# A change to a kernel

A Trainium2 kernel in Tile. Each change is traced through the code before it is run; then its result is given, and at the end why.

## The inputs

From the reference program:

~~~python
D_MODEL = 2048
BATCH = 1
SEQ = 256
DEPTH = 1
DEC_BATCH = 8
DEC_SEQ = 8
PAST_LEN = 2048
PAGE_SIZE = 128
RET_WIDTH = D_MODEL // 2
SGU_WIDTH = D_MODEL - RET_WIDTH
RET_HEADS = 8
RET_DK = RET_WIDTH // RET_HEADS
RET_DV = RET_WIDTH // RET_HEADS
SGU_GROUPS = 8
SGU_CH = SGU_WIDTH // SGU_GROUPS
CHUNK = 128
D_FF = 4 * D_MODEL
IN_WIDTH = 4 * RET_WIDTH + 2 * SGU_WIDTH
ROPE_THETA = 10000.0
EPS = 1e-6
kernel_name = "hybrid_retention_sgu_decoder_step"
_drawn_inputs = setup_inputs
def setup_inputs(seed: int = 0) -> dict:
    key = jax.random.key(seed)
    ks = jax.random.split(key, 24)
    f32 = jnp.float32
    nrm = lambda k, shape, s: jax.random.normal(k, shape, f32) * s
    return {
        "x_prompt": nrm(ks[0], (BATCH, SEQ, D_MODEL), 1.0),
        "x_sample": nrm(ks[1], (DEC_BATCH, DEC_SEQ, D_MODEL), 1.0),
        "state_ret": nrm(ks[2], (DEPTH, DEC_BATCH, RET_HEADS, RET_DK, RET_DV), 0.1),
        "c_prompt": nrm(ks[3], (BATCH, D_MODEL), 1.0),
        "c_sample": nrm(ks[4], (DEC_BATCH, D_MODEL), 1.0),
        "w_ada": nrm(ks[5], (DEPTH, D_MODEL, 6 * D_MODEL), D_MODEL ** -0.5),
        "b_ada": nrm(ks[6], (DEPTH, 6 * D_MODEL), 0.02),
        "g_pre_mix": 1.0 + nrm(ks[7], (DEPTH, D_MODEL), 0.02),
        "g_post_mix": 1.0 + nrm(ks[8], (DEPTH, D_MODEL), 0.02),
        "g_pre_ffn": 1.0 + nrm(ks[9], (DEPTH, D_MODEL), 0.02),
        "g_post_ffn": 1.0 + nrm(ks[10], (DEPTH, D_MODEL), 0.02),
        "w_in": nrm(ks[11], (DEPTH, D_MODEL, IN_WIDTH), D_MODEL ** -0.5),
        "w_s": nrm(ks[12], (DEPTH, SGU_GROUPS, CHUNK, CHUNK), 0.5 * CHUNK ** -0.5),
        "b_s": 1.0 + nrm(ks[13], (DEPTH, SGU_GROUPS, CHUNK), 0.02),
        "ln_g": 1.0 + nrm(ks[14], (DEPTH, SGU_WIDTH), 0.02),
        "ln_b": nrm(ks[15], (DEPTH, SGU_WIDTH), 0.02),
        "w_o": nrm(ks[16], (DEPTH, RET_WIDTH + SGU_WIDTH, D_MODEL), (RET_WIDTH + SGU_WIDTH) ** -0.5),
        "w_ff1": nrm(ks[17], (DEPTH, D_MODEL, D_FF), D_MODEL ** -0.5),
        "w_ff2": nrm(ks[18], (DEPTH, D_FF, D_MODEL), D_FF ** -0.5),
    }
def setup_inputs(seed=0):
    import zlib
    import numpy as np
    out = dict(_drawn_inputs(seed))
    spreads = {}
    factors = {'g_post_mix': 15.0,
     'g_pre_ffn': 54.34,
     'g_post_ffn': 81.103,
     'b_s': 61.833,
     'ln_g': 24.243,
     'ln_b': 23.996}
    for name, (base, spread) in spreads.items():
        noise = np.random.default_rng([zlib.crc32(name.encode()), seed]).standard_normal(out[name].shape)
        drawn = base * np.exp(spread * noise) if base else spread * noise
        out[name] = __import__('jax').numpy.asarray(drawn.astype(out[name].dtype))
    for name, factor in factors.items():
        out[name] = (out[name] * factor).astype(out[name].dtype)
    return out
~~~

## The kernel

This version passes the check below.

~~~python
from contextlib import ExitStack
import numpy as np
import concourse.bass as bass
from concourse import mybir
from concourse._compat import with_exitstack
F32 = mybir.dt.float32
F32R = mybir.dt.float32r
AF = mybir.ActivationFunctionType
ALU = mybir.AluOpType
P = 128
D = 2048
KB = D // P
TP = 256
NB = 8
NS = 8
TS = NB * NS
T = TP + TS
H = 8
DK = 128
PAST = 2048
FF = 4 * D
NC_FF = 4
EPS = 1e-6
NSLOT = 104
NRAW = 4
NHALF = 3
EXTRA_LAST = 16
EXTRA_G = 1
EXTRA_O = 1
GATE_AT = 17
WL_POOL = 3
NPOOL = 4
NY_G = 4
CHUNKS = [1, 1, 2, 4, 8]
N_ORDER = [40 + i for i in range(8)]
for _h in range(8):
    N_ORDER += [_h, 8 + _h, 16 + _h]
U_ORDER = [32 + i for i in range(8)]
U_EARLY = True
if U_EARLY:
    N_ORDER += U_ORDER
    G_ORDER = [24 + i for i in range(8)]
else:
    G_ORDER = U_ORDER + [24 + i for i in range(8)]
ZT = len(N_ORDER)
def _per_piece(ci):
    return 8 if ci == 0 else 16 // CHUNKS[ci]
def _w_in_pieces():
    out, k0 = [], 0
    for ci, kc in enumerate(CHUNKS):
        nt = _per_piece(ci)
        for q in range(0, ZT, nt):
            out.append((list(range(k0, k0 + kc)), N_ORDER[q : q + nt]))
        k0 += kc
    return out + [(list(range(KB)), [t]) for t in G_ORDER]
def _ada_groups():
    pre, k0 = [], 0
    for kc in CHUNKS:
        if kc == 1:
            pre.append([KB + k0, k0])
        else:
            pre += [[KB + k, KB + k + 1, k, k + 1] for k in range(k0, k0 + kc, 2)]
        k0 += kc
    gt1 = [[2 * KB + 4 * q + j for j in range(4)] for q in range(4)]
    ffn = [[4 * KB + k, 4 * KB + k + 1, 3 * KB + k, 3 * KB + k + 1] for k in range(0, KB, 2)]
    gt2 = [[5 * KB + 4 * q + j for j in range(4)] for q in range(4)]
    return pre, gt1, ffn, gt2
@with_exitstack
def hybrid_step(ctx: ExitStack, tc, A, O):
    nc = tc.nc
    slots = ctx.enter_context(tc.tile_pool(name="slots", bufs=NSLOT))
    wp = ctx.enter_context(tc.tile_pool(name="wp", bufs=2))
    cp = ctx.enter_context(tc.tile_pool(name="cp", bufs=1))
    tp = ctx.enter_context(tc.tile_pool(name="tp", bufs=4))
    ps_acc = ctx.enter_context(tc.tile_pool(name="ps_acc", bufs=4, space=bass.MemoryType.PSUM))
    ps_ada = ctx.enter_context(tc.tile_pool(name="ps_ada", bufs=1, space=bass.MemoryType.PSUM))
    ps_sm = ctx.enter_context(tc.tile_pool(name="ps_sm", bufs=3, space=bass.MemoryType.PSUM))
    uid = [0]
    def nm(s):
        uid[0] += 1
        return f"{s}_{uid[0]}"
    def slot(s="z", dt=F32, shape=(P, T)):
        return slots.tile(list(shape), dt, tag="slot", name=nm(s))
    def small(s="sm"):
        return ps_sm.tile([P, 512], F32, tag="sm", name=nm(s))
    V, S, G, PE = nc.vector, nc.scalar, nc.gpsimd, nc.tensor
    def tt(out, a, b, op, eng=None):
        (eng or V).tensor_tensor(out=out, in0=a, in1=b, op=op)
    def sam(t):
        return t[:, TP:T].rearrange("p (b s) -> p b s", b=NB)
    def smod(m, f):
        return m[:, f, 1:9].unsqueeze(2).broadcast_to([P, NB, NS])
    eps = cp.tile([P, 1], F32, name="eps")
    V.memset(eps, EPS)
    cT = cp.tile([P, KB, 9], F32, name="cT")
    S.dma_start(cT, A["c"])
    csil = cp.tile([P, KB, 32], F32, name="csil")
    V.memset(csil, 0.0)
    S.activation(csil[:, :, 0:9], cT, AF.Silu)
    warm = cp.tile([P, 1], F32, name="warm")
    S.activation(warm, csil[:, 0, 0:1], AF.Abs_reciprocal_sqrt, bias=eps)
    vec = cp.tile([P, 160], F32, name="vec")
    S.dma_start(vec, A["vec"])
    cst = cp.tile([P, A["cst"].shape[1]], F32, name="cst")
    S.dma_start(cst, A["cst"])
    ident = cst[:, 0:128]
    ones = cst[:, 128:256]
    sel = cst[:, 384:416]
    sdec = cst[:, 272:288]
    crs = cst[:, 288:352].rearrange("p (h s) -> p h s", h=H)
    bm = cst[:, 352:384].rearrange("p (q b) -> p q b", q=4)
    bada = vec[:, 0:96]
    gvec = [vec[:, 96 + 16 * i : 112 + 16 * i] for i in range(4)]
    b1 = cp.tile([P, 96], F32, name="b1")
    V.tensor_scalar_add(b1, bada, 1.0)
    A1, SH1, G1, A2, SH2, G2 = [
        cp.tile([P, KB, 9], F32, name=n) for n in ("A1", "SH1", "G1", "A2", "SH2", "G2")
    ]
    mods = [SH1, A1, G1, SH2, A2, G2]
    def rsqrt_(out, var, n):
        y, a = [slot("rq") if n == T else tp.tile([P, n], F32, tag=f"rq{n}", name=nm("rq")) for _ in range(2)]
        S.activation(y, var, AF.Abs_reciprocal_sqrt, bias=eps)
        V.scalar_tensor_tensor(out=a, in0=y, scalar=-0.5, in1=y, op0=ALU.mult, op1=ALU.mult)
        V.scalar_tensor_tensor(out=a, in0=var, scalar=EPS, in1=a, op0=ALU.add, op1=ALU.mult)
        V.scalar_tensor_tensor(out=out, in0=a, scalar=1.5, in1=y, op0=ALU.add, op1=ALU.mult)
    def mean_part(pm, q, first, last):
        PE.matmul(pm[:, :T], ones, q, start=first, stop=last)
    def mean_rsqrt(parts, pm=None):
        if pm is None:
            pm = small("pm")
            for i, q in enumerate(parts):
                mean_part(pm, q, i == 0, i == len(parts) - 1)
        r = slot("r")
        rsqrt_(r, pm[:, :T], T)
        return r
    ada_piece = [0]
    def ada_group(feats):
        ncol = P * len(feats)
        nk = 2048 // ncol
        acc = None
        for pc in range(KB // nk):
            w = wp.tile([P, 2048], F32, tag="raw", bufs=NRAW, name=nm("adaw"))
            nc.sync.dma_start(w, A["w_ada"][ada_piece[0]])
            ada_piece[0] += 1
            if acc is None:
                acc = ps_ada.tile([P, 512], F32, tag="ada", name=nm("ada"))
            for k in range(nk):
                kb = pc * nk + k
                j = kb % 4
                PE.matmul(
                    acc[32 * j : 32 * j + 32, :ncol],
                    csil[:, kb, :],
                    w[:, k * ncol : (k + 1) * ncol],
                    start=kb < 4,
                    stop=kb >= KB - 4,
                    tile_position=(0, 32 * j),
                )
            if pc == KB // nk - 1:
                nf = len(feats)
                part = wp.tile([P, 512], F32, tag="part", name=nm("part"))
                V.transpose(part[:, :ncol], acc[:, :ncol])
                pv = part[:, :ncol].rearrange("p (i q r) -> p i q r", i=nf, q=4)
                pt = small("adaT")
                for q in range(4):
                    PE.matmul(pt[32 * q : 32 * q + 32, : 9 * nf], sel, pv[:, :, q, 0:9], start=True, stop=True, tile_position=(0, 32 * q))
                for i, f in enumerate(feats):
                    six, kb = f // KB, f % KB
                    src = pt[:, 9 * i : 9 * i + 9]
                    dst = mods[six][:, kb, :]
                    if six in (0, 3):
                        V.tensor_scalar(dst, src, bada[:, f : f + 1], None, op0=ALU.add)
                    else:
                        sc = (b1 if six in (1, 4) else bada)[:, f : f + 1]
                        gi = {1: 0, 2: 1, 4: 2, 5: 3}[six]
                        V.tensor_scalar(dst, src, sc, gvec[gi][:, kb : kb + 1], op0=ALU.add, op1=ALU.mult)
            yield
    def ada_seq(groups):
        for g in groups:
            yield from ada_group(g)
    def steps(it, n):
        for _ in range(n):
            next(it, None)
    def load_w(src, ncol=KB, eng=None):
        w = wp.tile([P, 2048], F32, tag="raw", bufs=NRAW, name=nm("raw"))
        nc.sync.dma_start(w[:, : P * ncol], src)
        blocks = []
        for c0 in range(0, ncol, 8):
            n = P * min(8, ncol - c0)
            wh = wp.tile([P, 1024], F32R, tag="wh", bufs=NHALF, name=nm("wh"))
            wl = wp.tile([P, 1024], F32R, tag="wl", bufs=NHALF, name=nm("wl"))
            r = w[:, P * c0 : P * c0 + n]
            S.copy(wh[:, :n], r)
            tt(wl[:, :n], r, wh[:, :n].bitcast(F32), ALU.subtract, eng)
            for i in range(0, n, P):
                blocks.append((wh[:, i : i + P], wl[:, i : i + P]))
        return blocks
    def mm3(acc, w, a, start, stop):
        wh, wl = w
        ah, al = a
        PE.matmul(acc[:, :T], wh, ah, start=start, stop=False)
        PE.matmul(acc[:, :T], wh, al, start=False, stop=False)
        PE.matmul(acc[:, :T], wl, ah, start=False, stop=stop)
    def new_acc():
        return ps_acc.tile([P, 512], F32, tag="acc", name=nm("acc"))
    def split(src, eng=None):
        hi, lo = slot("hi", F32R), slot("lo", F32R)
        S.copy(hi, src)
        tt(lo, src, hi.bitcast(F32), ALU.subtract, eng)
        return hi, lo
    def modulate(xt, r, Am, Sm, f, eng=None):
        t = slot("mt")
        V.scalar_tensor_tensor(out=t[:, :TP], in0=xt[:, :TP], scalar=Am[:, f, 0:1], in1=r[:, :TP], op0=ALU.mult, op1=ALU.mult)
        eng = eng or G
        tt(t[:, TP:], xt[:, TP:], r[:, TP:], ALU.mult, eng)
        tt(sam(t), sam(t), smod(Am, f), ALU.mult, eng)
        tt(sam(t), sam(t), smod(Sm, f), ALU.add, eng)
        hi, lo = slot("hi", F32R), slot("lo", F32R)
        S.activation(hi[:, :TP], t[:, :TP], AF.Identity, bias=Sm[:, f, 0:1])
        S.copy(hi[:, TP:], t[:, TP:])
        hb = hi.bitcast(F32)
        V.scalar_tensor_tensor(out=lo[:, :TP], in0=t[:, :TP], scalar=Sm[:, f, 0:1], in1=hb[:, :TP], op0=ALU.add, op1=ALU.subtract)
        tt(lo[:, TP:], t[:, TP:], hb[:, TP:], ALU.subtract)
        return hi, lo
    k0s = [sum(CHUNKS[:i]) for i in range(len(CHUNKS))]
    g_pre, g_gt1, g_ffn, g_gt2 = _ada_groups()
    ada_a, ada_b = ada_seq(g_pre), ada_seq(g_gt1 + g_ffn)
    ada_c = ada_seq(g_gt2)
    x = [slot("x") for _ in range(KB)]
    for i in range(KB):
        (G if i % 3 == 2 else nc.sync).dma_start(x[i], A["x"][i])
    sqx = []
    for i in range(KB):
        sq = slot("sq")
        if i % 2 == 0:
            S.activation(sq, x[i], AF.Square)
            sqx.append(sq)
        else:
            tt(sq, x[i], x[i], ALU.mult)
            tt(sqx[-1], sqx[-1], sq, ALU.add)
            if i % 4 == 3:
                tt(sqx[-2], sqx[-2], sqx[-1], ALU.add)
                sqx.pop()
    r1 = mean_rsqrt(sqx)
    steps(ada_a, 2 * CHUNKS[0])
    gateT = [None] * 8
    rope = {}
    sg = {}
    def sgu_loads():
        def ld(n, cols, src, rows=P):
            t = slot(n)
            nc.sync.dma_start(t[:rows, :cols], src)
            return t
        sg["lng"] = [ld("lng", 256, A["ln_g"][j].partition_broadcast(P)) for j in range(4)]
        sg["lnb"] = [ld("lnb", 256, A["ln_b"][j].partition_broadcast(P)) for j in range(4)]
        sg["tri"] = ld("tri", 192, A["tri"])
        sg["ws"] = [ld("ws", 256, A["w_s"][j]) for j in range(4)]
        sg["wss"] = [ld("wss", 256, A["w_ss"][j], TS) for j in range(2)]
        sg["bs"] = [ld("bs", 256, A["b_s"][j].partition_broadcast(P)) for j in range(4)]
        for n in ("cos", "sin"):
            rope[n] = ld(n, T, A[n])
    def sgu(vs):
        lng, lnb, tri = sg["lng"], sg["lnb"], sg["tri"]
        for j in range(4):
            w = sg["ws"][j][:, :256].rearrange("p (g t) -> p g t", g=2)
            tt(w, w, tri[:, :P].unsqueeze(1).broadcast_to([P, 2, P]), ALU.mult, G)
        for j in range(2):
            w = sg["wss"][j][:TS, :256].rearrange("p (g t) -> p g t", g=4)
            tt(w, w, tri[:TS, P : P + TS].unsqueeze(1).broadcast_to([TS, 4, TS]), ALU.mult, G)
        for j in range(8):
            S.activation(vs[j], vs[j], AF.Gelu_apprx_tanh)
        rows = [P, P, TS]
        gv = [[slot("gv") for _ in range(4)] for _ in range(3)]
        st = [tp.tile([P, 4, 6], F32, tag="st", name=nm("st")) for _ in range(3)]
        mv = cp.tile([P, 3, 2], F32, name="sgu_mv")
        V.memset(mv, 1.0)
        rs = cp.tile([P, 3], F32, name="sgu_rs")
        for t in range(3):
            n = rows[t]
            for j in range(4):
                pt = small("gvT")
                for e in range(2):
                    PE.transpose(pt[:n, P * e : P * (e + 1)], vs[2 * j + e][:, P * t : P * t + n], ident)
                S.copy(gv[t][j][:n, :256], pt[:n, :256])
                V.bn_stats(st[t][:n, j, :], gv[t][j][:n, :256])
            V.bn_aggr(mv[:n, t, :], st[t][:n])
        rsqrt_(rs, mv[:, :, 1], 3)
        for t in (2, 0, 1):
            n = rows[t]
            for j in range(4):
                g = gv[t][j][:n, :256]
                V.tensor_scalar(g, g, mv[:n, t, 0:1], rs[:n, t : t + 1], op0=ALU.subtract, op1=ALU.mult)
                tt(g, g, lng[j][:n, :256], ALU.mult, G)
                tt(g, g, lnb[j][:n, :256], ALU.add, G)
                if t == 2:
                    nc.sync.dma_start(O["v"][j], g)
        sg["gv"] = gv
    def sgu_gate():
        gv = sg.pop("gv")
        for j in range(4):
            ws, wss, bs = sg["ws"][j], sg["wss"][j // 2], sg["bs"][j]
            for e in range(2):
                pg = small("gate")
                cs = slice(P * e, P * (e + 1))
                for t in range(2):
                    PE.matmul(pg[:, P * t : P * (t + 1)], gv[t][j][:, cs], ws[:, cs], start=True, stop=True)
                PE.matmul(pg[:, TP:T], gv[2][j][:TS, cs], wss[:TS, TS * (2 * (j % 2) + e) : TS * (2 * (j % 2) + e + 1)], start=True, stop=True)
                gt = slot("gate")
                tt(gt[:, :TP].rearrange("p (c t) -> p c t", c=2), pg[:, :TP].rearrange("p (c t) -> p c t", c=2),
                   bs[:, cs].unsqueeze(1).broadcast_to([P, 2, P]), ALU.add)
                tt(sam(gt), pg[:, TP:T].rearrange("p (b s) -> p b s", b=NB),
                   bs[:, P * e : P * e + NS].unsqueeze(1).broadcast_to([P, NB, NS]), ALU.add)
                gateT[2 * j + e] = gt
    def rot(q):
        sw = slot("sw")
        S.copy(sw[0:64, :], q[64:128, :])
        S.copy(sw[64:128, :], q[0:64, :])
        tt(q, q, rope["cos"], ALU.mult)
        tt(sw, sw, rope["sin"], ALU.mult)
        tt(q, q, sw, ALU.add)
    oT = [None] * 8
    q_pad = [cp.tile([P, 272], F32, name=f"q_pad{i}") for i in range(2)]
    s_pad = [cp.tile([P, P], F32, name=f"s_pad{i}") for i in range(2)]
    for t in q_pad + s_pad:
        G.memset(t, 0.0)
    def ijs(a):
        return a.rearrange("p (i j s) -> p i j s", i=2, j=4)
    def rows_ijs(a):
        return a.rearrange("p (j c) -> p j c", j=4)[:, :, 0:16].rearrange("p j (i s) -> p i j s", i=2)
    def ret_pair(qkv, pr, o, mv):
        kts, vts = slot("kts"), slot("vts")
        os_ = slot("os")
        s0s, qs = [], []
        for e in range(2):
            h = 2 * pr + e
            q, k, v = qkv[e]
            rot(q)
            rot(k)
            s0 = [slot("s0") for _ in range(4)]
            for i in range(4):
                nc.sync.dma_start(s0[i][:, :256], A["s0"][h, i])
            dm = slot("dm")
            nc.sync.dma_start(dm, A["dmask"][h])
            rw = slice(64 * e, 64 * e + 64)
            c0 = TP if e == 0 else TP - 64
            nr = 64 if e == 0 else 128
            pv = small("pv")
            for t in range(2):
                PE.transpose(pv[:, P * t : P * (t + 1)], v[:, P * t : P * (t + 1)], ident)
            PE.transpose(pv[:nr, 256:384], v[:, c0:T], ident)
            vt = slot("vt")
            V.tensor_copy(vt[:, :256], pv[:, :256])
            V.tensor_copy(vts[rw, :128], pv[rw, 256:384])
            pk = small("pk")
            for t in range(2):
                PE.transpose(pk[:, P * t : P * (t + 1)], k[:, P * t : P * (t + 1)], ident)
            PE.transpose(pk[:nr, 256:384], k[:, c0:T], ident)
            kt = slot("kt")
            for t in range(2):
                S.activation(kt[:, P * t : P * (t + 1)], pk[:, P * t : P * (t + 1)], AF.Copy, scale=sdec[:, 2 * h + t : 2 * h + t + 1])
            S.copy(kts[rw, :128], pk[rw, 256:384])
            sc = small("sc")
            PE.matmul(sc[:, 0:256], k[:, 0:128], q[:, 0:256], start=True, stop=True)
            PE.matmul(sc[:, 256:384], k[:, 128:256], q[:, 128:256], start=True, stop=True)
            PE.matmul(sc[:nr, 384:448], k[:, c0:T], q[:, TP:T], start=True, stop=True)
            sT, sT1, sp = slot("sT"), slot("sT1"), s_pad[pr % 2]
            tt(sT[:, :256], sc[:, :256], dm[:, :256], ALU.mult)
            tt(sT1[:, :128], sc[:, 256:384], dm[:, :128], ALU.mult)
            tt(rows_ijs(sp[rw, :]), ijs(sc[rw, 384:448]), ijs(dm[rw, TP:T]), ALU.mult)
            qp = q_pad[e]
            tt(qp[:].rearrange("p (i r) -> p i r", i=2)[:, :, 0:128].rearrange("p i (j c) -> p i j c", j=4)[:, :, :, 0:8],
               ijs(q[:, TP:T]), crs[:, h, :].unsqueeze(1).unsqueeze(1).broadcast_to([P, 2, 4, NS]), ALU.mult)
            po = small("po")
            PE.matmul(po[:, 0:128], sT[:, 0:128], vt[:, 0:128], start=True, stop=True)
            PE.matmul(po[:, 128:256], sT[:, 128:256], vt[:, 0:128], start=True, stop=False)
            PE.matmul(po[:, 128:256], sT1[:, 0:128], vt[:, 128:256], start=False, stop=True)
            PE.matmul(po[:, 256:384], sp[rw, :], vts[rw, :128], start=True, stop=False)
            for i in range(2):
                for j in range(4):
                    b = 4 * i + j
                    PE.matmul(po[32 * j : 32 * j + 32, 256:384], qp[:, 128 * i + 32 * j : 128 * i + 32 * j + 32],
                              s0[b // 2][:, P * (b % 2) : P * (b % 2) + P], start=False, stop=i == 1, tile_position=(0, 32 * j))
            later.append((h, kt, vt))
            o[h] = slot("o")
            S.copy(o[h][:, :256], po[:, :256])
            S.copy(os_[:, P * e : P * (e + 1)], po[:, 256:384])
            s6 = tp.tile([P, 3, 6], F32, tag="st6", name=nm("st6"))
            m_ = mv[:, h % 4]
            for t in range(2):
                V.bn_stats(s6[:, t, :], o[h][:, P * t : P * (t + 1)])
                V.bn_aggr(m_[:, t, :], s6[:, t, :])
            V.bn_stats(s6[:, 2, :], os_[:, P * e : P * (e + 1)])
            V.bn_aggr(m_[:, 2, :], s6[:, 2, :])
            s0s.append(s0)
        for i in range(4):
            ve = slot("ve")
            tt(ve[:, :256].rearrange("p (b e) -> p b e", b=2), vts[:, :128].unsqueeze(1).broadcast_to([P, 2, P]),
               bm[:, pr, 2 * i : 2 * i + 2].unsqueeze(2).broadcast_to([P, 2, P]), ALU.mult, G)
            pns = [small("pn") for _ in range(2)]
            for e in range(2):
                rw = slice(64 * e, 64 * e + 64)
                PE.matmul(pns[e][:, :256], kts[rw, :128], ve[rw, :256], start=True, stop=True)
            for e in range(2):
                h = 2 * pr + e
                g8 = float((1.0 - 2.0 ** (-5.0 - h)) ** NS)
                sb = s0s[e][i][:, :256]
                V.scalar_tensor_tensor(out=sb, in0=sb, scalar=g8, in1=pns[e][:, :256], op0=ALU.mult, op1=ALU.add)
                nc.sync.dma_start(O["ss"][h, i], sb)
        return os_
    later = []
    def prompt_state():
        h, kt, vt = later.pop(0)
        pp = small("pp")
        for t in range(2):
            PE.matmul(pp[:, :P], kt[:, P * t : P * (t + 1)], vt[:, P * t : P * (t + 1)], start=t == 0, stop=t == 1)
        st = slot("stp")
        S.copy(st[:, :P], pp[:, :P])
        nc.sync.dma_start(O["sp"][h], st[:, :P])
    def ret_norm(hs, o, oss, mv):
        rs = tp.tile([P, 12], F32, tag="rs12", name=nm("rs12"))
        rsqrt_(rs, mv[:].rearrange("p h t c -> p (h t) c")[:, :, 1], 12)
        for h in hs:
            os_ = oss[(h % 4) // 2]
            pt = small("oT")
            for t in range(3):
                src = o[h][:, P * t : P * (t + 1)] if t < 2 else os_[:, P * (h % 2) : P * (h % 2) + P]
                i = 3 * (h % 4) + t
                V.tensor_scalar(src, src, mv[:, h % 4, t, 0:1], rs[:, i : i + 1], op0=ALU.subtract, op1=ALU.mult)
                PE.transpose(pt[:, P * t : P * (t + 1)], src, ident)
            ot = slot("oT")
            S.copy(ot[:, :TP], pt[:, :TP])
            V.tensor_copy(ijs(ot[:, TP:]), rows_ijs(pt[:, 256:384]))
            oT[h] = ot
    z = {}
    hx = []
    pend = {"o": {}, "oss": [], "mv": None}
    mix = [None] * KB
    def mix_u(j, src):
        a = slot("act")
        S.activation(a, src, AF.Gelu_apprx_tanh)
        tt(a, a, gateT[j], ALU.mult)
        mix[8 + j] = split(a)
    def mix_g(j, src):
        a = slot("act")
        S.activation(a, src, AF.Silu)
        tt(a, a, oT[j], ALU.mult)
        mix[j] = split(a)
    def after_tile(ti):
        if ti == 7:
            sgu([z.pop(t) for t in N_ORDER[:8]])
        elif ti == GATE_AT:
            sgu_gate()
        elif ti >= 32:
            mix_u(ti - 32, z.pop(N_ORDER[ti]))
        elif ti > 7 and (ti - 8) % 6 == 5:
            pr = (ti - 8) // 6
            qkv = [[z.pop(c * 8 + 2 * pr + e) for c in range(3)] for e in range(2)]
            if pr % 2 == 0:
                pend["o"], pend["oss"] = {}, []
                pend["mv"] = tp.tile([P, 4, 3, 2], F32, tag="mv", bufs=2, name=nm("mv"))
            pend["oss"].append(ret_pair(qkv, pr, pend["o"], pend["mv"]))
            if pr % 2 == 1:
                ret_norm([2 * pr - 2, 2 * pr - 1, 2 * pr, 2 * pr + 1], pend["o"], pend["oss"], pend["mv"])
    pieces = _w_in_pieces()
    offs = [0]
    for ks, ts_ in pieces:
        offs.append(offs[-1] + P * P * len(ks) * len(ts_))
    def w_in_piece(i):
        ks, ts_ = pieces[i]
        n = len(ks) * len(ts_)
        return load_w(A["w_in"][offs[i] : offs[i + 1]].rearrange("(p c) -> p c", p=P), n, G if i < WL_POOL else V)
    piece = 0
    for ci, kc in enumerate(CHUNKS):
        k0 = k0s[ci]
        last = ci == len(CHUNKS) - 1
        for k in range(k0, k0 + kc):
            hx.append(modulate(x[k], r1, A1, SH1, k, V if ci == 0 else G))
        if last:
            sgu_loads()
        nt = _per_piece(ci)
        npc = -(-ZT // nt)
        extra = 2 * CHUNKS[ci + 1] if not last else EXTRA_LAST
        done = 0
        for g in range(npc):
            w = w_in_piece(piece)
            piece += 1
            want = extra * (g + 1) // npc
            steps(ada_b if last else ada_a, want - done)
            done = want
            for t in range(min(nt, ZT - g * nt)):
                ti = g * nt + t
                f = N_ORDER[ti]
                acc = new_acc()
                for k in range(kc):
                    mm3(acc, w[t * kc + k], hx[k0 + k], k == 0, k == kc - 1)
                if ci == 0:
                    z[f] = slot("z")
                    if ti % 3 == 2:
                        V.tensor_copy(z[f], acc[:, :T])
                    else:
                        S.copy(z[f], acc[:, :T])
                elif kc == 1 and ti % 2 == 0:
                    tmp = slot("zt")
                    S.copy(tmp, acc[:, :T])
                    tt(z[f], z[f], tmp, ALU.add, G)
                else:
                    tt(z[f], z[f], acc[:, :T], ALU.add)
                if last:
                    after_tile(ti)
    for gi, f in enumerate(G_ORDER):
        w = w_in_piece(piece)
        piece += 1
        steps(ada_b, EXTRA_G)
        acc = new_acc()
        for k in range(KB):
            mm3(acc, w[k], hx[k], k == 0, k == KB - 1)
        (mix_u if f >= 32 else mix_g)(f % 8, acc[:, :T])
    def project(name, base, n, act, order, first4, extra, done, w0=None):
        m = 0
        while m < n:
            if m == 0 and first4:
                accs = [new_acc() for _ in range(4)]
                for pc in range(4):
                    w = w0 if w0 and pc == 0 else load_w(A[name][base + pc])
                    extra()
                    for kk in range(4):
                        k = order[4 * pc + kk]
                        for i in range(4):
                            mm3(accs[i], w[4 * kk + i], act[k], pc == 0 and kk == 0, pc == 3 and kk == 3)
                for i in range(4):
                    done(i, accs[i])
                m = 4
                continue
            w = load_w(A[name][base + m])
            extra()
            acc = new_acc()
            for i in range(KB):
                k = order[i]
                mm3(acc, w[k], act[k], i == 0, i == KB - 1)
            done(m, acc)
            m += 1
    xs = [None] * KB
    gm = [None] * KB
    sums = {}
    def add_sq(key, src, final):
        sq = slot("sq")
        S.activation(sq, src, AF.Square)
        if key not in sums:
            sums[key] = [sq]
        elif final:
            sums[key].append(sq)
        else:
            tt(sums[key][0], sums[key][0], sq, ALU.add, G)
    def scale_by(src, Gm, f):
        t = slot("gm")
        V.tensor_scalar(t[:, :TP], src[:, :TP], Gm[:, f, 0:1], None, op0=ALU.mult)
        tt(sam(t), src[:, TP:T].rearrange("p (b s) -> p b s", b=NB), smod(Gm, f), ALU.mult)
        return t
    def done_o(m, acc):
        add_sq("m", acc[:, :T], m == KB - 1)
        gm[m] = scale_by(acc, G1, m)
        xs[m] = slot("x")
        nc.sync.dma_start(xs[m], A["x"][m])
    ks_o = list(range(8, 16)) + list(range(8))
    nat = list(range(KB))
    project("w_o", 0, KB, mix, ks_o, True, lambda: steps(ada_b, EXTRA_O), done_o)
    w0 = load_w(A["w_ff1"][0])
    rm = mean_rsqrt(sums["m"])
    x1 = xs
    pm1 = small("pm")
    for f in list(range(KB - NPOOL, KB)) + list(range(KB - NPOOL)):
        e = V if f < KB - NPOOL else G
        tt(gm[f], gm[f], rm, ALU.mult, e)
        tt(xs[f], xs[f], gm[f], ALU.add, e)
        if e is G:
            tt(gm[f], x1[f], x1[f], ALU.mult, G)
        else:
            S.activation(gm[f], x1[f], AF.Square)
            if f % 4 == 3:
                steps(ada_b, 1)
            if f % 3 == 2:
                for _ in range(2):
                    prompt_state()
    while later:
        prompt_state()
    for f in range(KB):
        mean_part(pm1, gm[f], f == 0, f == KB - 1)
    r2 = mean_rsqrt(None, pm1)
    steps(ada_b, 100)
    h2 = [modulate(x1[f], r2, A2, SH2, f) for f in range(KB)]
    facc = [None] * KB
    for c in range(NC_FF):
        act = [None] * KB
        def done_1(m, acc):
            rl, a = slot("rl"), slot("a")
            S.activation(rl, acc[:, :T], AF.Relu)
            tt(a, rl, rl, ALU.mult, G)
            act[m] = split(a)
        project("w_ff1", 16 * c, KB, h2, nat, c == 0, lambda: steps(ada_c, 1) if c < 2 else None, done_1, w0 if c == 0 else None)
        def done_2(m, acc):
            if c == 0:
                facc[m] = slot("f")
                S.copy(facc[m], acc[:, :T])
                return
            tt(facc[m], facc[m], acc[:, :T], ALU.add)
            if c == NC_FF - 1:
                add_sq("f", facc[m], m == KB - 1)
                facc[m] = scale_by(facc[m], G2, m)
        project("w_ff2", 16 * c, KB, act, nat, False, lambda: None, done_2)
    rf = mean_rsqrt(sums["f"])
    for f in list(range(KB - NY_G, KB)) + list(range(KB - NY_G)):
        e = G if f >= KB - NY_G else V
        tt(facc[f], facc[f], rf, ALU.mult, e)
        tt(facc[f], facc[f], x1[f], ALU.add, e)
        (S if f % 2 else nc.sync).dma_start(O["y"][f], facc[f])
def _consts():
    f4 = np.float32
    inv = f4(1.0) / (10000.0 ** (np.arange(0, DK, 2) / DK)).astype(f4)
    pos = np.concatenate([np.arange(TP), np.tile(PAST + np.arange(NS), NB)]).astype(f4)
    ang = (inv[:, None] * pos[None, :]).astype(f4)
    cos = np.concatenate([np.cos(ang)] * 2, 0).astype(f4)
    sin = np.concatenate([-np.sin(ang), np.sin(ang)], 0).astype(f4)
    gam = 1.0 - 2.0 ** (-5.0 - np.arange(H, dtype=np.float64))
    sc = DK ** -0.5
    dm = np.zeros((H, P, T))
    m, n = np.arange(P)[:, None], np.arange(TP)[None, :]
    sb, ss = np.divmod(np.arange(TS), NS)
    same = (sb[:, None] == sb[None, :]) & (ss[None, :] >= ss[:, None])
    for h in range(H):
        dm[h, :, :TP] = np.where(n >= m, gam[h] ** np.maximum(n - m, 0), 0.0) * sc
        blk = np.where(same, gam[h] ** np.maximum(ss[None, :] - ss[:, None], 0), 0.0) * sc
        dm[h, :TS, TP:] = blk
        dm[h, TS:, TP:] = blk
    cst = np.zeros((P, 416))
    cst[:, 0:128] = np.eye(P)
    cst[:, 128:256] = 1.0 / D
    cst[:, 384:416] = np.tile(np.eye(32), (4, 1))
    for h in range(H):
        for t in range(2):
            cst[:, 272 + 2 * h + t] = gam[h] ** (TP - 1 - (P * t + np.arange(P))) * sc
        cst[:, 288 + 8 * h : 296 + 8 * h] = gam[h] ** (np.arange(NS) + 1.0)
    for pr in range(4):
        for b in range(NB):
            for e in range(2):
                col = np.where(sb == b, gam[2 * pr + e] ** (NS - 1.0 - ss), 0.0) * sc
                cst[64 * e : 64 * e + 64, 352 + 8 * pr + b] = col
    tri = np.zeros((P, 192))
    tri[:, :P] = np.arange(P)[None, :] >= np.arange(P)[:, None]
    tri[:TS, P:] = same
    return {"cos": cos, "sin": sin, "dmask": dm.astype(f4), "cst": cst.astype(f4), "tri": tri.astype(f4)}
def _layout(i):
    g = {k: np.asarray(v) for k, v in i.items()}
    f = np.ascontiguousarray
    r = _consts()
    x = np.concatenate([g["x_prompt"].reshape(TP, D), g["x_sample"].reshape(TS, D)], 0)
    r["x"] = f(x.T).reshape(KB, P, T)
    c = np.concatenate([g["c_prompt"].reshape(1, D), g["c_sample"].reshape(NB, D)], 0)
    r["c"] = f(c.T.reshape(KB, P, 9).transpose(1, 0, 2))
    vecs = [g["b_ada"], g["g_pre_mix"], g["g_post_mix"], g["g_pre_ffn"], g["g_post_ffn"]]
    r["vec"] = f(np.concatenate([v.reshape(-1, P) for v in vecs], 0).T)
    r["ln_g"] = f(g["ln_g"].reshape(4, 256))
    r["ln_b"] = f(g["ln_b"].reshape(4, 256))
    ws = g["w_s"][0]
    r["w_s"] = f(ws.transpose(2, 0, 1).reshape(P, 4, 256).transpose(1, 0, 2))
    wss = np.tile(ws[:, :NS, :NS].transpose(2, 0, 1), (NB, 1, NB))
    r["w_ss"] = f(wss.reshape(TS, 2, 256).transpose(1, 0, 2))
    r["b_s"] = f(g["b_s"].reshape(4, 256))
    s0 = g["state_ret"][0].reshape(4, 2, H, DK, DK)
    r["s0"] = f(s0.transpose(2, 0, 3, 1, 4).reshape(H, 4, P, 256))
    wa = g["w_ada"][0].reshape(KB, P, 96, P)
    out = []
    for gr in sum(_ada_groups(), []):
        nk = 16 // len(gr)
        blk = wa[:, :, gr, :].reshape(KB // nk, nk, P, len(gr) * P)
        out.append(blk.transpose(0, 2, 1, 3).reshape(KB // nk, P, 2048))
    r["w_ada"] = f(np.concatenate(out, 0))
    wi = g["w_in"][0].reshape(KB, P, 48, P)
    out = []
    for ks, ts_ in _w_in_pieces():
        out.append(wi[ks][:, :, ts_, :].transpose(1, 2, 0, 3).reshape(-1))
    r["w_in"] = f(np.concatenate(out, 0))
    def full(w, order, first4):
        k, n = w.shape
        w4 = w.reshape(KB, P, n // P, P)
        out = w4.transpose(2, 1, 0, 3).reshape(n // P, P, 2048).copy()
        if first4:
            for pc in range(4):
                ks = order[4 * pc : 4 * pc + 4]
                out[pc] = w4[ks][:, :, :4, :].transpose(1, 0, 2, 3).reshape(P, 2048)
        return out
    nat = list(range(KB))
    r["w_o"] = f(full(g["w_o"][0], list(range(8, 16)) + list(range(8)), True))
    r["w_ff1"] = f(full(g["w_ff1"][0], nat, True))
    w2 = g["w_ff2"][0]
    r["w_ff2"] = f(np.concatenate([full(w2[D * c : D * (c + 1)], nat, False) for c in range(NC_FF)], 0))
    return r
_OUTS = {
    "y": (KB, P, T),
    "sp": (H, P, P),
    "ss": (H, 4, P, 256),
    "v": (4, TS, 256),
}
def kernel(**inputs):
    import concourse.bacc as _bacc
    import concourse.tile as _tile
    from concourse.bass_utils import run_bass_kernel_spmd as _run
    nc = _bacc.Bacc("TRN2", target_bir_lowering=False, num_devices=1)
    arrays, A, O = {}, {}, {}
    for name, a in _layout(inputs).items():
        arrays[f"in_{name}_dram"] = a
        A[name] = nc.dram_tensor(f"in_{name}_dram", a.shape, mybir.dt.from_np(a.dtype), kind="ExternalInput").ap()
    for name, shape in _OUTS.items():
        O[name] = nc.dram_tensor(f"out_{name}_dram", shape, F32, kind="ExternalOutput").ap()
    with _tile.TileContext(nc) as tc:
        hybrid_step(tc, A, O)
    r = _run(nc, [arrays], core_ids=[0])
    o = {k: np.asarray(r.results[0][f"out_{k}_dram"]) for k in _OUTS}
    y = o["y"].reshape(D, T).T
    yp = np.ascontiguousarray(y[:TP]).reshape(1, TP, D)
    ys = np.ascontiguousarray(y[TP:]).reshape(NB, NS, D)
    sp = o["sp"].reshape(1, 1, H, DK, DK)
    ss = o["ss"].reshape(H, 4, P, 2, P).transpose(1, 3, 0, 2, 4).reshape(1, NB, H, DK, DK)
    v = o["v"].transpose(1, 0, 2).reshape(1, NB, NS, 1024)
    return yp, ys, np.ascontiguousarray(sp), np.ascontiguousarray(ss), np.ascontiguousarray(v)
~~~

## The check

Each version is built for the chip and then run in the instruction-level simulator with its race detector on. The run must end, and the outputs must be finite and agree with the reference within bounds. A version can fail by a data race, a semaphore race, a deadlock, NaN or inf, wrong values, a read of memory that it has not written, or a refusal by the build. The simulator fills memory that was never written with NaN and refuses most reads of bytes that still belong to an earlier tile. Tile gives a tile its slot at its first write; tiles of one tag take their slots in the order in which the code first writes them, while other ready work may be reordered; a deadlock over slots is found when the kernel is built.

## Change 1, to the kernel above

~~~diff
--- before.py
+++ after.py
@@ -21,16 +21,13 @@
 FF = 4 * D
 NC_FF = 4
 EPS = 1e-6
-NSLOT = 104
+NSLOT = 90
 NRAW = 4
 NHALF = 3
 EXTRA_LAST = 16
 EXTRA_G = 1
 EXTRA_O = 1
 GATE_AT = 17
-WL_POOL = 3
-NPOOL = 4
-NY_G = 4
 CHUNKS = [1, 1, 2, 4, 8]
 N_ORDER = [40 + i for i in range(8)]
 for _h in range(8):
@@ -69,6 +66,7 @@
 def hybrid_step(ctx: ExitStack, tc, A, O):
     nc = tc.nc
     slots = ctx.enter_context(tc.tile_pool(name="slots", bufs=NSLOT))
+    quads = ctx.enter_context(tc.tile_pool(name="quads", bufs=4))
     wp = ctx.enter_context(tc.tile_pool(name="wp", bufs=2))
     cp = ctx.enter_context(tc.tile_pool(name="cp", bufs=1))
     tp = ctx.enter_context(tc.tile_pool(name="tp", bufs=4))
@@ -81,6 +79,8 @@
         return f"{s}_{uid[0]}"
     def slot(s="z", dt=F32, shape=(P, T)):
         return slots.tile(list(shape), dt, tag="slot", name=nm(s))
+    def quad(s):
+        return quads.tile([P, 4, T], F32, tag="quad", name=nm(s))
     def small(s="sm"):
         return ps_sm.tile([P, 512], F32, tag="sm", name=nm(s))
     V, S, G, PE = nc.vector, nc.scalar, nc.gpsimd, nc.tensor
@@ -225,21 +225,18 @@
     g_pre, g_gt1, g_ffn, g_gt2 = _ada_groups()
     ada_a, ada_b = ada_seq(g_pre), ada_seq(g_gt1 + g_ffn)
     ada_c = ada_seq(g_gt2)
-    x = [slot("x") for _ in range(KB)]
-    for i in range(KB):
-        (G if i % 3 == 2 else nc.sync).dma_start(x[i], A["x"][i])
+    xq = [quad("x") for _ in range(4)]
+    x = [xq[i // 4][:, i % 4, :] for i in range(KB)]
+    for i in range(4):
+        nc.sync.dma_start(xq[i], A["x"][i])
     sqx = []
-    for i in range(KB):
-        sq = slot("sq")
-        if i % 2 == 0:
-            S.activation(sq, x[i], AF.Square)
-            sqx.append(sq)
-        else:
-            tt(sq, x[i], x[i], ALU.mult)
-            tt(sqx[-1], sqx[-1], sq, ALU.add)
-            if i % 4 == 3:
-                tt(sqx[-2], sqx[-2], sqx[-1], ALU.add)
-                sqx.pop()
+    for i in range(4):
+        sa = wp.tile([P, 2, T], F32, tag="wh", bufs=NHALF, name=nm("sqa"))
+        sb = wp.tile([P, 2, T], F32, tag="wl", bufs=NHALF, name=nm("sqb"))
+        S.activation(sa, xq[i][:, 0:2, :], AF.Square)
+        tt(sb, xq[i][:, 2:4, :], xq[i][:, 2:4, :], ALU.mult)
+        tt(sa, sa, sb, ALU.add)
+        sqx += [sa[:, 0, :], sa[:, 1, :]]
     r1 = mean_rsqrt(sqx)
     steps(ada_a, 2 * CHUNKS[0])
     gateT = [None] * 8
@@ -250,18 +247,22 @@
             t = slot(n)
             nc.sync.dma_start(t[:rows, :cols], src)
             return t
-        sg["lng"] = [ld("lng", 256, A["ln_g"][j].partition_broadcast(P)) for j in range(4)]
-        sg["lnb"] = [ld("lnb", 256, A["ln_b"][j].partition_broadcast(P)) for j in range(4)]
+        def row4(n, src):
+            t = quad(n)
+            nc.sync.dma_start(t[:, :, :256], src)
+            return t
+        sg["lng"] = row4("lng", A["ln_g"].partition_broadcast(P))
+        sg["lnb"] = row4("lnb", A["ln_b"].partition_broadcast(P))
         sg["tri"] = ld("tri", 192, A["tri"])
-        sg["ws"] = [ld("ws", 256, A["w_s"][j]) for j in range(4)]
+        sg["ws"] = row4("ws", A["w_s"])
         sg["wss"] = [ld("wss", 256, A["w_ss"][j], TS) for j in range(2)]
-        sg["bs"] = [ld("bs", 256, A["b_s"][j].partition_broadcast(P)) for j in range(4)]
+        sg["bs"] = row4("bs", A["b_s"].partition_broadcast(P))
         for n in ("cos", "sin"):
             rope[n] = ld(n, T, A[n])
     def sgu(vs):
         lng, lnb, tri = sg["lng"], sg["lnb"], sg["tri"]
         for j in range(4):
-            w = sg["ws"][j][:, :256].rearrange("p (g t) -> p g t", g=2)
+            w = sg["ws"][:, j, :256].rearrange("p (g t) -> p g t", g=2)
             tt(w, w, tri[:, :P].unsqueeze(1).broadcast_to([P, 2, P]), ALU.mult, G)
         for j in range(2):
             w = sg["wss"][j][:TS, :256].rearrange("p (g t) -> p g t", g=4)
@@ -289,15 +290,15 @@
             for j in range(4):
                 g = gv[t][j][:n, :256]
                 V.tensor_scalar(g, g, mv[:n, t, 0:1], rs[:n, t : t + 1], op0=ALU.subtract, op1=ALU.mult)
-                tt(g, g, lng[j][:n, :256], ALU.mult, G)
-                tt(g, g, lnb[j][:n, :256], ALU.add, G)
+                tt(g, g, lng[:n, j, :256], ALU.mult, G)
+                tt(g, g, lnb[:n, j, :256], ALU.add, G)
                 if t == 2:
                     nc.sync.dma_start(O["v"][j], g)
         sg["gv"] = gv
     def sgu_gate():
         gv = sg.pop("gv")
         for j in range(4):
-            ws, wss, bs = sg["ws"][j], sg["wss"][j // 2], sg["bs"][j]
+            ws, wss, bs = sg["ws"][:, j, :], sg["wss"][j // 2], sg["bs"][:, j, :]
             for e in range(2):
                 pg = small("gate")
                 cs = slice(P * e, P * (e + 1))
@@ -467,7 +468,7 @@
     def w_in_piece(i):
         ks, ts_ = pieces[i]
         n = len(ks) * len(ts_)
-        return load_w(A["w_in"][offs[i] : offs[i + 1]].rearrange("(p c) -> p c", p=P), n, G if i < WL_POOL else V)
+        return load_w(A["w_in"][offs[i] : offs[i + 1]].rearrange("(p c) -> p c", p=P), n)
     piece = 0
     for ci, kc in enumerate(CHUNKS):
         k0 = k0s[ci]
@@ -538,7 +539,7 @@
                 mm3(acc, w[k], act[k], i == 0, i == KB - 1)
             done(m, acc)
             m += 1
-    xs = [None] * KB
+    xs = [None] * 4
     gm = [None] * KB
     sums = {}
     def add_sq(key, src, final):
@@ -558,32 +559,29 @@
     def done_o(m, acc):
         add_sq("m", acc[:, :T], m == KB - 1)
         gm[m] = scale_by(acc, G1, m)
-        xs[m] = slot("x")
-        nc.sync.dma_start(xs[m], A["x"][m])
+        if m % 4 == 0:
+            xs[m // 4] = quad("xs")
+            nc.sync.dma_start(xs[m // 4], A["x"][m // 4])
     ks_o = list(range(8, 16)) + list(range(8))
     nat = list(range(KB))
+    S.activation(warm, csil[:, 0, 0:1], AF.Abs_reciprocal_sqrt, bias=eps)
     project("w_o", 0, KB, mix, ks_o, True, lambda: steps(ada_b, EXTRA_O), done_o)
     w0 = load_w(A["w_ff1"][0])
     rm = mean_rsqrt(sums["m"])
-    x1 = xs
+    x1 = [xs[f // 4][:, f % 4, :] for f in range(KB)]
     pm1 = small("pm")
-    for f in list(range(KB - NPOOL, KB)) + list(range(KB - NPOOL)):
-        e = V if f < KB - NPOOL else G
-        tt(gm[f], gm[f], rm, ALU.mult, e)
-        tt(xs[f], xs[f], gm[f], ALU.add, e)
-        if e is G:
-            tt(gm[f], x1[f], x1[f], ALU.mult, G)
-        else:
-            S.activation(gm[f], x1[f], AF.Square)
-            if f % 4 == 3:
-                steps(ada_b, 1)
-            if f % 3 == 2:
-                for _ in range(2):
-                    prompt_state()
+    for f in range(KB):
+        tt(gm[f], gm[f], rm, ALU.mult)
+        tt(x1[f], x1[f], gm[f], ALU.add)
+        S.activation(gm[f], x1[f], AF.Square)
+        mean_part(pm1, gm[f], f == 0, f == KB - 1)
+        if f % 4 == 3:
+            steps(ada_b, 1)
+        if f % 4 == 1:
+            for _ in range(2):
+                prompt_state()
     while later:
         prompt_state()
-    for f in range(KB):
-        mean_part(pm1, gm[f], f == 0, f == KB - 1)
     r2 = mean_rsqrt(None, pm1)
     steps(ada_b, 100)
     h2 = [modulate(x1[f], r2, A2, SH2, f) for f in range(KB)]
@@ -607,10 +605,9 @@
                 facc[m] = scale_by(facc[m], G2, m)
         project("w_ff2", 16 * c, KB, act, nat, False, lambda: None, done_2)
     rf = mean_rsqrt(sums["f"])
-    for f in list(range(KB - NY_G, KB)) + list(range(KB - NY_G)):
-        e = G if f >= KB - NY_G else V
-        tt(facc[f], facc[f], rf, ALU.mult, e)
-        tt(facc[f], facc[f], x1[f], ALU.add, e)
+    for f in range(KB):
+        tt(facc[f], facc[f], rf, ALU.mult)
+        tt(facc[f], facc[f], x1[f], ALU.add)
         (S if f % 2 else nc.sync).dma_start(O["y"][f], facc[f])
 def _consts():
     f4 = np.float32
@@ -652,7 +649,7 @@
     f = np.ascontiguousarray
     r = _consts()
     x = np.concatenate([g["x_prompt"].reshape(TP, D), g["x_sample"].reshape(TS, D)], 0)
-    r["x"] = f(x.T).reshape(KB, P, T)
+    r["x"] = f(x.T.reshape(4, 4, P, T).transpose(0, 2, 1, 3))
     c = np.concatenate([g["c_prompt"].reshape(1, D), g["c_sample"].reshape(NB, D)], 0)
     r["c"] = f(c.T.reshape(KB, P, 9).transpose(1, 0, 2))
     vecs = [g["b_ada"], g["g_pre_mix"], g["g_post_mix"], g["g_pre_ffn"], g["g_post_ffn"]]
@@ -660,7 +657,7 @@
     r["ln_g"] = f(g["ln_g"].reshape(4, 256))
     r["ln_b"] = f(g["ln_b"].reshape(4, 256))
     ws = g["w_s"][0]
-    r["w_s"] = f(ws.transpose(2, 0, 1).reshape(P, 4, 256).transpose(1, 0, 2))
+    r["w_s"] = f(ws.transpose(2, 0, 1).reshape(P, 4, 256))
     wss = np.tile(ws[:, :NS, :NS].transpose(2, 0, 1), (NB, 1, NB))
     r["w_ss"] = f(wss.reshape(TS, 2, 256).transpose(1, 0, 2))
     r["b_s"] = f(g["b_s"].reshape(4, 256))
~~~

### Trace

1. Hunks in diff order.
- NSLOT goes from 104 to 90. WL_POOL, NPOOL and NY_G are removed.
- Pool `quads` is added: tag "quad", 4 bufs of [P,4,T].
- x becomes four quads, loaded by four sync DMAs. Squares go into tags "wh" and "wl".
- `lng`, `lnb`, `ws` and `bs` become quads. Their readers in `sgu` and `sgu_gate` are re-indexed.
- `w_in_piece` drops its engine argument.
- `xs` becomes four quads, and a second `warm` activation is added.
- The post-w_o loop runs on V, with `mean_part` inside it and `prompt_state` at f%4==1.
- The final loop runs on V.
- The host layouts of x and w_s change.

2. Removed names: do any readers remain? WL_POOL was read in `w_in_piece`, NPOOL in the x1 loop, NY_G in the last loop. All three readers are rewritten, and `load_w` with eng=None uses V. No stale name is left.

3. Space, in bytes per partition.
- slots: 90×1280 = 115200. quads: 4×5120 = 20480.
- wp: raw 32768, wh 12288, wl 12288, part 4096, so 61440.
- cp: cT 576, csil 2048, vec 640, cst 1664, b1 384, mods 3456, q_pad 2176, s_pad 1024, plus four small tiles at 32 each, about 12100.
- tp: about 1600.
- Sum: about 210820. The Trainium skill's SBUF page gives about 208 KiB usable, 212992. It fits, narrowly.

4. Host layouts. `x.T.reshape(4, 4, P, T).transpose(0, 2, 1, 3)` gives [quad, p, k%4, T], so `xq[i // 4][:, i % 4, :]` is feature block i. w_s is now [P,4,256], with column block j holding groups 2j and 2j+1, as `ws[:, cs]` reads it. `A["ln_g"].partition_broadcast(P)` gives [P,4,256], matching `t[:, :, :256]`. Readers stay inside the first 256 columns, so the unwritten 64 are never touched.

5. Squares. sa is [P,2,T], 2560 B, inside the 4096 B tag. Four sa tiles are live in `sqx`, but NHALF is 3: does the fourth stall for good? sa_3 needs sa_0 released. sa_0's last readers are `mean_part` matmuls 0 and 1, which need only `ones`, sa_0 and a fresh pm bank. They are ready before sa_3 exists, and other ready work may be reordered ahead. Each sb is released by its add. No cycle. The eight parts cover sixteen blocks: blocks 4i and 4i+2 share one, 4i+1 and 4i+3 the other.

6. Quad order: x×4, lng, lnb, ws, bs, xs×4. lng takes xq0, whose last reader is `modulate(x[3])` in chunk ci=2. bs takes xq3, last read by `modulate(x[15])`, which precedes `sgu_loads()`. The xs quads need lng and lnb (last read in `sgu`) and ws and bs (last read in `sgu_gate`, ti=17), all before w_o. The sync queue can hold at those DMAs, but the awaited modulates depend only on loads already issued. This tag does not block.

7. Slot tag with 90, at `sgu` (ti=7).
- z: `ZT` = 8+24+8 = 40, all created at ci=0. hx: 16 pairs = 32. Loads left in slots: tri, wss×2, cos, sin = 5. Total 77.
- After the mask multiplies tri goes, leaving 76. gv adds 12, giving at most 88.
- The same count for the old code is 40+32+20+12 = 104, exactly its NSLOT, so the counting agrees with a constant that worked. 88 fits in 90.

8. Next slot peak: `ret_pair` for pr=0, at ti=13, since (13-8)%6 == 5. The gate comes later, at GATE_AT = 17, so gv and wss are still held. Live on entry: z 32 (eight popped by `sgu`), hx 32 (needed until G_ORDER ends), cos and sin 2, wss 2, gv 12. Sum 80, counting the six q, k, v tiles of the pair.

9. e=0, in first-write order:
- sw twice, each released after the add.
- s0×4: 84. dm: 85. The v transposes release v: 84.
- vt 85, vts 86, kt 87, kts 88. sc releases k: 87. sT 88, sT1 89.
- dm released after `sp`, q after `qp`, sT and sT1 after po: 85. o 86, os_ 87.

Ten new tiles stay: s0×4, vt, kt, vts, kts, o, os_. `later.append((h, kt, vt))` holds kt and vt until `prompt_state`, after w_o. s0 is held until the pn loop after both heads.

10. e=1 starts at 87.
- sw comes and goes.
- s0×4 needs 91. Can something go early? v1 is read only by three transposes into pv, which need no slot, so it is released: 90.
- dm needs one: k1 is read by the pk transposes and sc matmuls, and pv, pk, sc fit the three "sm" banks. Released: 90.
- vt needs one: q1 is read by sc and the `qp` multiply, neither needing a slot. Released: 90.
- kt needs one more. Count: 80-6 = 74, plus ten from e=0, plus s0×4, dm and vt, makes 90. kt would be the 91st, then sT 92 and sT1 93.

11. Could any of the 90 be released without kt?
- dm waits on the sT, sT1 and `sp` products, and sT's first write follows kt's in the tag.
- s0, kts and vts wait on the pn loop; its `ve` slot comes after kt.
- o and os_ are read in `ret_norm`, at the second pair.
- gv and wss are read by the gate matmuls, whose `small("gate")` banks follow this pair's po and pn in tag "sm", and po needs sT.
- The remaining z tiles go to later pairs and `mix_u`: the q, k and u tiles want a later slot, and the v tiles are read by transposes into pv banks, which follow this pair's po in tag "sm". hx is read by every G_ORDER piece. cos and sin serve later `rot` calls.

Nothing is left to free one. The old code also held ws×4 and bs×4 here: 93+8 = 101, within 104. The change moved those eight out but removed fourteen slots.

12. Remaining places. `x1[f]` views are written on V and read by the Square on S, with tile dependencies between them. `mean_part` reads gm[f] after that Square, in one pm1 group from f==0 to KB-1. `prompt_state` runs at f=1,5,9,13, two each, eight in all. PSUM "sm" holds pm1 plus pp and adaT, within three. The `warm` rewrite uses eps and csil, long written.

13. Weighing: the slot shortage in the second head of the first pair is independent of schedule, since even with every early release kt wants a 91st of 90 slots. It would be found when the kernel is built. Space is tight but fits, and the new layouts and quad order hold. The forecast is a slot deadlock.

Verdict before the run: it deadlocks (chance of passing: 5 in 100).

### Result

The version deadlocked.

~~~text
DeadlockException: Deadlock detected!
Tile kt_574_2949 (needed by I-2950, InstActivation from kernel.py::360) is waiting for a slot of tag 'slot' of pool 'slots' (bufs=90); all of that tag's slots are held by cos_454_2220, dm_570_2936, gv_488_2505, gv_489_2506, gv_490_2507, gv_491_2508, gv_492_2509, gv_493_2510, gv_494_2511, gv_495_2512, gv_496_2513, gv_497_2514, gv_498_2515, gv_499_2516, hi_126_498, hi_209_811, hi_212_822, hi_23_187, hi_294_1275, hi_297_1286, hi_300_1297, hi_303_1308, hi_424_2123, hi_427_2134, hi_430_2145, hi_433_2156, hi_436_2167, hi_439_2178, hi_442_2189, hi_445_2200, kt_557_2879, kts_544_2843, lo_127_499, lo_2 [cut]
Tile xs_1089_5957 (needed by I-5958, InstDMACopy from kernel.py::564) is waiting for a slot of tag 'quad' of pool 'quads' (bufs=4); all of that tag's slots are held by bs_453_2218, ws_450_2212, xs_1032_5567, xs_1049_5659.
Tile part_903_4612 (needed by I-4613, InstStreamTranspose from kernel.py::161) is waiting for a slot of tag 'part' of pool 'wp' (bufs=2); all of that tag's slots are held by part_631_3234, part_783_3994.
Tile ada_919_4701 (needed by I-4702, InstMatmult from kernel.py::150) is waiting for a slot of tag 'ada' of pool 'ps_ada' (bufs=1); all of that tag's slots are held by ada_860_4361.
Tile raw_956_4989 (needed by I-4990, InstDMACopy from kernel.py::185) is waiting for a slot of tag 'raw' of pool 'wp' (bufs=4); all of that tag's slots are held by adaw_918_4699, adaw_929_4772, adaw_939_4844, adaw_949_4916.
If the tiles on a line above must be live at the same time, raise bufs= for their tag or give some of them another tag.
  line 710, in kernel: with _tile.TileContext(nc) as tc:
~~~

## Trying a fix

Steps 10 and 11 found it: `kt_574_2949` is the 91st claim on bufs=90 in pair 0's second head, while `gv_488` to `gv_499` wait for a gate at ti=17. Gating before ti=13 turns fourteen held slots into eight; raising NSLOT would overrun step 3's space.

~~~diff
--- before.py
+++ after.py
@@ -28,5 +28,5 @@
 EXTRA_G = 1
 EXTRA_O = 1
-GATE_AT = 17
+GATE_AT = 12
 CHUNKS = [1, 1, 2, 4, 8]
 N_ORDER = [40 + i for i in range(8)]
~~~

At ti=12 the gates need at most 80+8 = 88 slots. Releasing twelve gv and two wss leaves 74 before pair 0, whose second head peaks at 88 by code order; pairs 1 and 3 enter at 75 and peak at 89. ti=12 starts no pair, so no branch is skipped. Space stays about 210820 bytes. The main risks are that one-slot margin, the narrow space total, and a fault in later code that the deadlock hid. Chance of passing: 87 in 100.

The patched version passed the check.

The pass confirms that 90 slots are enough once the gates run after tile 12, and that no later deadlock, space shortage or wrong value was hidden; the patched version was not run on a chip. The intermediate slot counts were not printed. The remark on raising `NSLOT` needs one limit: by step 3's total a single further slot of 1280 bytes would still fit, but `sT` would then be a 92nd claim, and two further slots come to about 213380 bytes, over 212992. The patch cures the fault for the check and keeps `NSLOT = 90` and every quad. It gives up five tiles of w_in matmuls that stood between `sgu` and its gate matmuls.

## Why change 1 failed

The rule is the one stated under the check: a tile takes its slot at its first write, in code order within a tag. `dm` is freed only after the `sT` and `sT1` products, and those tiles are first written after `kt`, so the wait closes on itself.

What protected these lines before was `NSLOT = 104`: the same order took 93 by step 10's count, plus ws×4 and bs×4, or 101. With the second head's `q` held until the `qp` multiply, as in code order, it is 102, still within 104. Change 1 moved those eight tiles to `quads` but removed fourteen slots.

On a chip. The build stops while the instructions are being ordered, so no program exists and nothing reaches a chip.

The trace in hindsight. Steps 9 to 11 decided the case and hold, with 87 slots after the first head, 90 at the second head's `vt`, and `kt` as the 91st. The first run also settles step 5's doubt, since no 'wh' or 'wl' tile waits. Step 6's quad tag does appear as waiting, but its holders `ws_450` and `bs_453` wait for the gate, behind the slot stall; the patched version passed with the quads unchanged, which fits a mere consequence. Step 3's space, step 4's layouts and step 12's places were carried unchanged into the patched version, and they passed there.

To carry over. When a change lowers the bufs of a shared tag because some tiles moved out, recount the tag at every later peak, not just the one where the moved tiles were loaded. Here `sgu` needed at most 88 of 90, but the second head of the first `ret_pair` needed more than 90.
